# A change to a kernel

A Trainium2 kernel in raw Bass. Each change is traced through the code before it is run; then its result is given, and at the end why.

## The inputs

From the reference program:

~~~python
D_MODEL = 1024
BATCH = 1
SEQ = 512
DEPTH = 1
GRID_W = 64
MEM_LEN = 256
EPS = 1e-6
NEG_INF = -1e30
NA_HEADS = 8
NA_WIDTH = D_MODEL // 2
NA_HEAD_DIM = NA_WIDTH // NA_HEADS
NA_WIN_ROWS = 8
NA_WIN_COLS = 16
NA_QBLOCK_COLS = 16
NA_KBLOCK_COLS = NA_QBLOCK_COLS + NA_WIN_COLS
POOL_SIZES = (2, 4, 8, 16)
POOL_WIDTH = D_MODEL // 2
POOL_GROUP = POOL_WIDTH // len(POOL_SIZES)
XA_HEADS = 4
XA_WIDTH = D_MODEL // 2
XA_HEAD_DIM = XA_WIDTH // XA_HEADS
N_BRANCH = 3
IN_COLS = 3 * NA_WIDTH + POOL_WIDTH + XA_WIDTH + N_BRANCH * D_MODEL
PEER_HEADS = 8
PEER_KEYS = 128
PEER_EXPERTS = PEER_KEYS * PEER_KEYS
PEER_QDIM = 256
PEER_TOPK = 16
PEER_CHUNK = 64
kernel_name = 'hybrid_na_pool_memxattn_peer_encoder'
_drawn_inputs = setup_inputs
def setup_inputs(seed: int = 0) -> dict:
    key = jax.random.key(seed)
    ks = jax.random.split(key, 24)
    f32 = jnp.float32
    L = DEPTH
    def nrm(k, shape, scale):
        return jax.random.normal(k, shape, f32) * scale
    def gain(k, shape):
        return 1.0 + 0.05 * jax.random.normal(k, shape, f32)
    return {
        'x': nrm(ks[0], (BATCH, SEQ, D_MODEL), 1.0),
        'mem': nrm(ks[1], (BATCH, MEM_LEN, D_MODEL), 1.0),
        'mix_norm_g': gain(ks[2], (L, D_MODEL)),
        'mem_norm_g': gain(ks[3], (L, D_MODEL)),
        'w_in': nrm(ks[4], (L, D_MODEL, IN_COLS), D_MODEL ** -0.5),
        'gate_b': nrm(ks[5], (L, N_BRANCH * D_MODEL), 0.1),
        'w_mem_kv': nrm(ks[6], (L, D_MODEL, 2 * XA_WIDTH), D_MODEL ** -0.5),
        'na_q_g': gain(ks[7], (L, NA_HEAD_DIM)),
        'na_k_g': gain(ks[8], (L, NA_HEAD_DIM)),
        'na_rpb': nrm(ks[9], (L, NA_HEADS, 2 * NA_WIN_ROWS - 1, 2 * NA_WIN_COLS - 1), 0.5),
        'pool_w': nrm(ks[10], (L, len(POOL_SIZES), POOL_GROUP, POOL_GROUP), POOL_GROUP ** -0.5),
        'pool_scale': gain(ks[11], (L, POOL_WIDTH)),
        'xa_q_g': gain(ks[12], (L, XA_HEAD_DIM)),
        'xa_k_g': gain(ks[13], (L, XA_HEAD_DIM)),
        'w_branch_na': nrm(ks[14], (L, NA_WIDTH, D_MODEL), NA_WIDTH ** -0.5),
        'w_branch_pool': nrm(ks[15], (L, POOL_WIDTH, D_MODEL), POOL_WIDTH ** -0.5),
        'w_branch_xa': nrm(ks[16], (L, XA_WIDTH, D_MODEL), XA_WIDTH ** -0.5),
        'w_out': nrm(ks[17], (L, D_MODEL, D_MODEL), D_MODEL ** -0.5),
        'ffn_norm_g': gain(ks[18], (L, D_MODEL)),
        'peer_w_q': nrm(ks[19], (L, D_MODEL, PEER_HEADS * PEER_QDIM), D_MODEL ** -0.5),
        'peer_sub_keys': nrm(ks[20], (L, PEER_HEADS, 2, PEER_KEYS, PEER_QDIM // 2), (PEER_QDIM // 2) ** -0.5),
        'peer_u': nrm(ks[21], (L, PEER_EXPERTS, D_MODEL), D_MODEL ** -0.5),
        'peer_v': nrm(ks[22], (L, PEER_EXPERTS, D_MODEL), 0.5),
    }
def setup_inputs(seed=0):
    import zlib
    import numpy as np
    out = dict(_drawn_inputs(seed))
    spreads = {}
    factors = {'mem_norm_g': 3.691,
     'na_q_g': 3.702,
     'na_k_g': 3.868,
     'xa_q_g': 5.034,
     'xa_k_g': 4.423,
     'pool_scale': 3.396}
    for name, (base, spread) in spreads.items():
        noise = np.random.default_rng([zlib.crc32(name.encode()), seed]).standard_normal(out[name].shape)
        drawn = base * np.exp(spread * noise) if base else spread * noise
        out[name] = jnp.asarray(drawn.astype(out[name].dtype))
    for name, factor in factors.items():
        out[name] = (out[name] * factor).astype(out[name].dtype)
    return out
~~~

## The kernel

This version passes the check below. Parts that the changes do not touch are left out, as marked.

~~~python
import numpy as np
import concourse.bass as bass
from concourse import mybir
from concourse.alu_op_type import AluOpType as ALU
F32 = mybir.dt.float32
F32R = mybir.dt.float32r
U32 = mybir.dt.uint32
ACT = mybir.ActivationFunctionType
AX_X = mybir.AxisListType.X
P = 128
D = 1024
KD = D // P
T = 512
TT = T // P
M = 256
MT = M // P
W = 512
KW = W // P
NORM_EPS = 1e-6
MASKED = -1e30
GRID_R, GRID_C = 8, 64
# ... lines 22 to 36 left out
HALF = 512
# ... lines 38 to 44 left out
    for sem, value in waits:
# ... lines 46 to 49 left out
def bank4(bank):
    return bank[:].rearrange("p (a b) -> p a b", a=4)
N_KV, N_MIX, N_GATE, N_OUT, N_WQ = 2, 5, KD, 2, 4
FIRST_GATE = N_KV + N_MIX
FIRST_OUT = FIRST_GATE + N_GATE
FIRST_WQ = FIRST_OUT + N_OUT
LOADS = FIRST_WQ + N_WQ
PARTS = 4
NT = MT + TT
LAG = PARTS - 1
def is_gate(load):
    return FIRST_GATE <= load < FIRST_OUT
def count_pieces():
    pieces, done, ready, first = [], [], {}, []
    n = 0
    for load in range(LOADS):
        first.append(len(pieces))
        banks = MT if load < N_KV else 3 if is_gate(load) else TT
        for k in range(KD):
            pieces.append((load, k))
            if k == KD - 1:
                for i in range(banks):
# ... lines 72 to 76 left out
        if is_gate(load):
            for b in range(3):
                pieces.append((load, KD + b))
# ... lines 80 to 83 left out
PIECES, PIECE_DONE, BANK_READY, FIRST_PIECE = count_pieces()
def piece_source(mem_, p):
    load, k = PIECES[p]
    if is_gate(load):
        if k >= KD:
            return mem_["wbr_raw"][:, load % 2, (k - KD) * W:(k - KD + 1) * W]
        return mem_["wring"][:, load % 2, k * 3 * P:(k + 1) * 3 * P]
    return mem_["wring"][:, load % 2, k * W:(k + 1) * W]
def piece_loaded(eng, sem, p):
    load, k = PIECES[p]
    if k == 0:
        eng.wait_ge(sem["w_loaded"][load % 2], 16 * (load // 2 + 1))
    if k == KD:
        eng.wait_ge(sem["wbr_loaded"][load % 2], 16 * ((load - FIRST_GATE) // 2 + 1))
def round_piece(act, mem_, sem, p):
    piece_loaded(act, sem, p)
    if p >= PARTS:
        act.wait_ge(sem["pe_steps"], PIECE_DONE[p - PARTS])
    src = piece_source(mem_, p)
    act.activation(mem_["wr_part"][:, p % PARTS, 0:src.shape[1]], src, ACT.Copy).then_inc(sem["w_rounded"], 1)
def rest_of_piece(pool, mem_, sem, p):
    pool.wait_ge(sem["w_rounded"], p + 1)
    if p >= PARTS:
        pool.wait_ge(sem["pe_steps"], PIECE_DONE[p - PARTS])
    src = piece_source(mem_, p)
    n = src.shape[1]
    pool.tensor_tensor(mem_["wl_part"][:, p % PARTS, 0:n], src, mem_["wr_part"][:, p % PARTS, 0:n].bitcast(F32),
                       ALU.subtract).then_inc(sem["w_split"], 1)
def load_weights(sp, sem, mem_, io, n):
    if n >= 2:
        last = FIRST_PIECE[n - 1] - (3 if is_gate(n - 2) else 0)
# ... lines 115 to 120 stand in the diff
    return pe.matmul(out, a[1], b[0], start=False, stop=stop)
def piece_products(pe, mem_, sem, p, banks, lhs, rhs, free=None):
    load, k = PIECES[p]
    pe.wait_ge(sem["w_split"], p + 1)
    for i, bank in enumerate(banks):
        if free and k == 0:
            pe.wait_ge(sem["prod_copied"], free(i))
        last = three_passes(pe, bank, [lhs(i, n) for n in (0, 1)], [rhs(i, n) for n in (0, 1)],
                            k == 0, k == KD - 1)
        if k == KD - 1 or i == len(banks) - 1:
            last.then_inc(sem["pe_steps"], 1)
HALVES = [(0, 0), (1, 0), (0, 1), (1, 1)] + [(i, half) for i in range(MT, NT) for half in range(2)]
TILE_AT = [(0, 3), (0, 6), (1, 1), (1, 4)]
def split_turned(dve, mem_, sem, name, bank, gain, dst_r, dst_l, n):
    tmp = mem_["turned"][:, n % 2, :].rearrange("p (a b) -> p a b", a=4)
    dve.wait_ge(sem[name + "_turned"], n + 1)
    dve.tensor_tensor(tmp, bank4(bank), gain.unsqueeze(2).to_broadcast([P, 4, P]),
                      ALU.mult).then_inc(sem[name + "_gained"], 1)
    dve.wait_ge(sem[name + "_gained"], n + 1)
    dve.tensor_copy(dst_r, tmp).then_inc(sem[name + "_rounded"], 1)
    dve.wait_ge(sem[name + "_rounded"], n + 1)
    dve.tensor_tensor(dst_l, tmp, dst_r.bitcast(F32), ALU.subtract).then_inc(sem[name + "_split"], 1)
TURNS = 2 + 3 * TT
TURN_AT = [(4, 1), (4, 2), (4, 3), (4, 4), (4, 5), (4, 6), (5, 1), (5, 3), (5, 5), (5, 7),
# ... lines 145 to 154 stand in the diff
    ppad, pooled = mem_["ppad"], mem_["yT"][:, 1]
    xn = (mem_["xnr"], mem_["xnl"])
# ... lines 157 to 162 stand in the diff
        u -= XA_PAIRS
        h0 = 4 * (u % 4 // 2) + u % 2
        return True, u // 4, (h0, h0 + 2)
    def copied_before(load):
        return MT * min(load, N_KV) + TT * max(load - N_KV, 0)
    STAGES = [(MT * XA_H, XA_D), (TT * NA_H, NA_D), (TT * NA_H, NA_D), (TT * XA_H, XA_D)]
    GROUP0 = [0, 8, 40, 72]
    GAIN0 = [2 * NA_D + XA_D, 0, NA_D, 2 * NA_D]
    ROOT_AT = 4
    with nc.Block() as block:
        @block.sync
        def _(sp):
            for i in range(MT):
                sp.dma_start(x[:, i, :], io["mem"][i * P:(i + 1) * P, :]).then_inc(sem["x_loaded"][i], 16)
            sp.dma_start(mem_["consts"][:], io["consts"]).then_inc(sem["consts_loaded"], 16)
            load_weights(sp, sem, mem_, io, 0)
            for i in range(TT):
                sp.dma_start(x[:, MT + i, :], io["x"][i * P:(i + 1) * P, :]).then_inc(sem["x_loaded"][MT + i], 16)
            load_weights(sp, sem, mem_, io, 1)
            sp.dma_start(mem_["gains"][:], io["gains"]).then_inc(sem["gains_loaded"], 16)
            for n in range(2, FIRST_GATE):
                load_weights(sp, sem, mem_, io, n)
            for v in range(3):
# ... lines 186 to 197 stand in the diff
            def turn_halves(n0, count):
                for n in range(n0, n0 + count):
                    i, half = HALVES[n]
                    pe.wait_ge(sem["x_normed"], i + 1)
                    if n >= 2:
                        pe.wait_ge(sem["x_gained"], n - 1)
                    for q in range(4):
                        k = 4 * half + q
                        last = pe.transpose(bank4(turn_bank[n % 2])[:, q, :], x[:, i, k * P:(k + 1) * P], ident)
                    last.then_inc(sem["x_turned"], 1)
            def turn_heads(n):
                stage = 0 if n < 2 else 1 + (n - 2) // TT
                pe.wait_ge(sem["normed"], stage + 1)
                if n >= 2:
                    pe.wait_ge(sem["turn_copied"], n - 1)
                for q in range(4):
                    if n < 2:
                        src = kvmem[:, 0, q % 2, (2 * n + q // 2) * P:(2 * n + q // 2 + 1) * P]
                    else:
                        f = (n - 2) % TT
                        src = nraw[:, stage - 1, q, f * P:(f + 1) * P]
                    last = pe.transpose(bank4(turn_bank[n % 2])[:, q, :], src, ident)
# ... lines 220 to 222 left out
            for p in range(LAST):
                load, k = PIECES[p]
                rows = [w[:, p % PARTS, :] for w in wparts]
                free = (lambda i: copied_before(load - 1) + min(i, MT - 1 if load <= N_KV else TT) + 1) if load else None
# ... lines 227 to 230 left out
                if load < N_KV:
                    piece_products(pe, mem_, sem, p, [b[:] for b in prod_bank[0:MT]],
                                   lambda i, n: memn[n][:, k, i * P:(i + 1) * P], lambda i, n: rows[n], free)
                elif load < N_KV + 4:
                    piece_products(pe, mem_, sem, p, [b[:] for b in prod_bank],
                                   lambda i, n: xn[n][:, k, i * P:(i + 1) * P], lambda i, n: rows[n], free)
                else:
                    piece_products(pe, mem_, sem, p, [b[:] for b in prod_bank],
                                   lambda i, n: rows[n][:, i * P:(i + 1) * P], lambda i, n: xn[n][:, k, :], free)
# ... lines 240 to 244 left out
            def scores(u):
                if u == 0:
                    pe.wait_ge(sem["turn_copied"], TURNS)
                if u >= 2:
                    pe.wait_ge(sem["logits"], u - 1)
                na, i, heads = pair_of(u)
                for e, h in enumerate(heads):
                    if na:
                        rows = slice(64 * (h % 2), 64 * (h % 2) + 64)
                        lhsT = qkxT[rows, 0, h // 2, i * P:(i + 1) * P]
                        rhs = qkxT[rows, 1, h // 2, KEY0[i]:KEY0[i] + M]
                    else:
                        lhsT, rhs = qkxT[:, 2, h, i * P:(i + 1) * P], kmT[:, h, :]
                    last = pe.matmul(score_bank[u % 2][:, e * M:(e + 1) * M], lhsT, rhs, start=True, stop=True)
                last.then_inc(sem["scored"], 1)
            def turn(u):
                pe.wait_ge(sem["probs"], u + 1)
                if u >= 2:
                    pe.wait_ge(sem["probsT_copied"], u - 1)
                for q in range(4):
                    last = pe.transpose(bank4(turn_bank[u % 2])[:, q, :],
                                        mem_["prob"][:, u % 2, q * P:(q + 1) * P], ident)
                last.then_inc(sem["probsT"], 1)
            def values(u):
                pe.wait_ge(sem["probsT_copied"], u + 1)
                if u == 0:
# ... lines 271 to 278 stand in the diff
                        if na:
# ... lines 280 to 289 stand in the diff
            for s in range(PAIRS + 3):
                if s < PAIRS:
                    scores(s)
                if 0 <= s - 2 < PAIRS:
# ... lines 294 to 300 stand in the diff
                    pe.wait_ge(sem["pool_scaled"], g - 1)
                pe.matmul(pool_bank[g % 2][:], mem_["pool_w"][:, g, :], pooled[:, g, :],
                          start=True, stop=True).then_inc(sem["pool_mixed"], 1)
        @block.scalar
        def _(act):
            def square(i):
                act.wait_ge(sem["x_loaded"][i], 16)
                if i:
                    act.wait_ge(sem["x_squares"], i)
                act.activation(mem_["junk"][:], x[:, i, :], ACT.Square,
                               accum_out=mem_["ss"][:, i:i + 1]).then_inc(sem["x_squares"], 1)
                act.wait_ge(sem["x_squares"], i + 1)
                act.activation(mem_["sd"][:, i:i + 1], mem_["ss"][:, i:i + 1], ACT.Sqrt,
                               scale=1.0 / D, bias=mem_["eps"][:, 0:1]).then_inc(sem["x_roots"], 1)
            def copy_products(load):
                for i in range(MT if load < N_KV else TT):
                    act.wait_ge(sem["pe_steps"], BANK_READY[load, i])
                    src = prod_bank[i][:]
# ... lines 319 to 324 left out
                    else:
                        dst = ppad[:, i, PAD:PAD + T].rearrange("p (r c) -> p c r", c=GRID_C)
                        src = src.rearrange("p (c r) -> p c r", r=GRID_R)
                    if load == N_KV + 4 and i == 0:
                        act.wait_ge(sem["pads_cleared"], 1)
                    act.activation(dst, src, ACT.Copy).then_inc(sem["prod_copied"], 1)
                    if load == N_KV + 3:
                        act.wait_ge(sem["prod_copied"], copied_before(load) + i + 1)
                        act.sem_inc(sem["v_copied"], 1)
            def root(stage):
                n, dim = STAGES[stage]
                act.wait_ge(sem["sums"], stage + 1)
                g0 = GROUP0[stage]
                act.activation(mem_["gsd"][:, g0:g0 + n], mem_["gss"][:, g0:g0 + n], ACT.Sqrt,
                               scale=1.0 / dim, bias=mem_["eps"][:, 0:1]).then_inc(sem["roots"], 1)
            def copy_turn(n):
                act.wait_ge(sem["turn_ready"], n + 1)
                if n < 2:
                    dst = kmT[:, 2 * n:2 * n + 2, :].rearrange("p a b -> p (a b)")
                else:
                    dst = qkxT[:, (n - 2) // TT, (n - 2) % TT, :]
                act.activation(dst, turn_bank[n % 2][:], ACT.Copy).then_inc(sem["turn_copied"], 1)
            act.wait_ge(sem["eps_set"], 1)
# ... lines 348 to 355 stand in the diff
                for n, where in enumerate(TURN_AT):
                    if at == where:
                        copy_turn(n)
                if at and at[1] == KD - 1:
# ... lines 360 to 366 stand in the diff
                        act.wait_ge(sem["probsT"], s - 1)
                    for e in range(2):
                        last = act.activation(mem_["prob"][:, s % 2, e * M:(e + 1) * M],
                                              mem_["logit"][:, s % 2, e * M:(e + 1) * M], ACT.Exp,
                                              bias=mem_["nmax"][:, 2 * s + e:2 * s + e + 1], scale=1.0,
                                              accum_out=mem_["total"][:, 2 * s + e:2 * s + e + 1])
                    last.then_inc(sem["exps"], 1)
                u = s - 2
                if 0 <= u < PAIRS:
                    act.wait_ge(sem["probsT"], u + 1)
                    if u >= 2:
# ... lines 378 to 388 stand in the diff
                        src = src[rows]
# ... lines 390 to 402 stand in the diff
                    pool.memset(ppad[:], 0.0).then_inc(sem["pads_cleared"], 1)
            rows = mem_["wsum"]
            step = 0
            for g in range(4):
                pool.wait_ge(sem["prod_copied"], copied_before(N_KV + 4) + g + 1)
                src = ppad[:, g, :]
                lo, hi = 0, T + 2 * PAD
                half = 1
                for level in range(g + 1):
                    shift_lo, shift_hi = (1, 0) if level == 0 else (half // 2, half // 2)
                    lo, hi = lo + shift_lo, hi - shift_hi
                    dst = rows[:, level % 2, :]
                    pool.tensor_tensor(dst[:, lo:hi], src[:, lo - shift_lo:hi - shift_lo],
                                       src[:, lo + shift_hi:hi + shift_hi], ALU.add).then_inc(sem["pool_step"], 1)
                    step += 1
                    pool.wait_ge(sem["pool_step"], step)
                    src = dst
                    half *= 2
                w = POOL[g]
                mean = rows[:, g % 2, PAD:PAD + T]
                pool.tensor_scalar(mean, mean, 1.0 / w, None, ALU.mult).then_inc(sem["pool_step"], 1)
                step += 1
                pool.wait_ge(sem["pool_step"], step)
                for e, cols in ((0, slice(0, PAD)), (1, slice(T - PAD, T))):
                    pool.tensor_tensor(mean[:, cols], mean[:, cols], mem_["edge"][:, g, e, :],
                                       ALU.mult).then_inc(sem["pool_step"], 1)
                    step += 1
                pool.wait_ge(sem["pool_step"], step)
                pool.tensor_tensor(pooled[:, g, :].rearrange("p (c r) -> p c r", r=GRID_R),
                                   mean.rearrange("p (r c) -> p c r", c=GRID_C),
# ... lines 433 to 438 stand in the diff
            source = [kvmem[:, 0], nraw[:, 0], nraw[:, 1], nraw[:, 2]]
            need = [MT, copied_before(N_KV + 1), copied_before(N_KV + 2), copied_before(N_KV + 3)]
            def normalise_tile(i):
                dve.wait_ge(sem["x_roots"], i + 1)
                dve.reciprocal(mem_["rstd"][:, i:i + 1], mem_["sd"][:, i:i + 1]).then_inc(sem["x_rstd"], 1)
                dve.wait_ge(sem["x_rstd"], i + 1)
                dve.tensor_scalar(x[:, i, :], x[:, i, :], mem_["rstd"][:, i:i + 1], None,
                                  ALU.mult).then_inc(sem["x_normed"], 1)
            def split_half(n):
                i, half = HALVES[n]
                g, dst, t0 = (mem_["mem_g"], memn, i * P) if i < MT else (mem_["mix_g"], xn, (i - MT) * P)
                where = (slice(None), slice(4 * half, 4 * half + 4), slice(t0, t0 + P))
                split_turned(dve, mem_, sem, "x", turn_bank[n % 2], g[:, 4 * half:4 * half + 4],
                             dst[0][where], dst[1][where], n)
            def sums(s):
                n, dim = STAGES[s]
                dve.wait_ge(sem["prod_copied"], need[s])
# ... lines 456 to 496 left out
            def logits(u):
# ... lines 498 to 501 left out
                out, src = mem_["logit"][:, u % 2, :], score_bank[u % 2][:]
                if na:
                    v = VARIANT[i]
                    dve.wait_ge(sem["masked"], v + 1)
                    dve.scalar_tensor_tensor(out.rearrange("p (a b) -> p a b", a=2),
                                             src.rearrange("p (a b) -> p a b", a=2), NA_D ** -0.5,
                                             bias[:, v, heads[0]:heads[1] + 1:2, :],
                                             ALU.mult, ALU.add).then_inc(sem["logits"], 1)
                else:
                    dve.tensor_scalar(out, src, XA_D ** -0.5, None, ALU.mult).then_inc(sem["logits"], 1)
                dve.wait_ge(sem["logits"], u + 1)
                dve.tensor_reduce(mem_["nmax"][:, 2 * u:2 * u + 2], out.rearrange("p (a b) -> p a b", a=2), AX_X,
                                  ALU.max, negate=True).then_inc(sem["maxima"], 1)
            def normalise(u):
                dve.wait_ge(sem["exps"], u + 1)
                dve.reciprocal(mem_["inv"][:, 2 * u:2 * u + 2], mem_["total"][:, 2 * u:2 * u + 2]
                               ).then_inc(sem["invs"], 1)
                dve.wait_ge(sem["invs"], u + 1)
                for e in range(2):
                    p = mem_["prob"][:, u % 2, e * M:(e + 1) * M]
                    last = dve.tensor_scalar(p, p, mem_["inv"][:, 2 * u + e:2 * u + e + 1], None, ALU.mult)
                last.then_inc(sem["probs"], 1)
            for s in range(PAIRS + 1):
                if s in (0, 2, 4):
                    add_mask(s // 2)
                if s < PAIRS:
                    logits(s)
                if s >= 1:
# ... lines 530 to 541 stand in the diff
            def load_branch(cc):
                if cc >= 2:
                    sp.wait_ge(sem["w_split"], FIRST_PIECE[FIRST_GATE + cc - 1])
                sp.dma_start(mem_["wbr_raw"][:, (FIRST_GATE + cc) % 2, :], io["w_branch"][cc]
                             ).then_inc(sem["wbr_loaded"][(FIRST_GATE + cc) % 2], 16)
            for cc in range(2):
                load_branch(cc)
            for cc in range(2, N_GATE):
                load_weights(sp, sem, mem_, io, FIRST_GATE + cc)
                load_branch(cc)
            for i in range(TT):
                sp.dma_start(h[:, i, :], io["x"][i * P:(i + 1) * P, :]).then_inc(sem["h_loaded"], 16)
            for n in range(FIRST_OUT, FIRST_WQ + 2):
                load_weights(sp, sem, mem_, io, n)
        @block.gpsimd
        def _(pool):
            for p in range(START, STOP):
                rest_of_piece(pool, mem_, sem, p)
        @block.tensor
        def _(pe):
            for p in range(START, STOP):
                load, k = PIECES[p]
# ... lines 564 to 570 stand in the diff
                                   lambda b, n: rows[n][:, b * P:(b + 1) * P], lambda b, n: xn[n][:, k, :])
                elif is_gate(load):
# ... lines 573 to 583 stand in the diff
                else:
                    half = load - FIRST_OUT
                    if k == 0 and half == 0:
                        pe.wait_ge(sem["merged_split"], KD)
                        pe.wait_ge(sem["gates"], 3 * N_GATE)
                        pe.wait_ge(sem["gated"], 3 * N_GATE)
                    piece_products(pe, mem_, sem, p, [b[:] for b in bank[4 * half:4 * half + 4]],
                                   lambda i, n: merged[n][:, k, i * P:(i + 1) * P], lambda i, n: rows[n])
# ... lines 592 to 599 stand in the diff
                        job = 3 * cc + b
# ... lines 601 to 615 stand in the diff
                cc, b = divmod(job, 3)
                dve.wait_ge(sem["gates"], job + 1)
                dve.wait_ge(sem["pe_steps"], BANK_READY[FIRST_GATE + cc, 3 + b])
                dst = merged32[:, cc, :] if b == 0 else tmp[:, b - 1, :]
                if b and cc:
                    dve.wait_ge(sem["merged"], 2 * (cc - 1) + b)
                dve.tensor_tensor(dst, branch_bank[job % 2][:], gate[:, job % 4, :],
                                  ALU.mult).then_inc(sem["gated"], 1)
                dve.wait_ge(sem["gated"], job + 1)
                if b:
                    if b == 2:
                        dve.wait_ge(sem["merged"], 2 * cc + 1)
                    dve.tensor_tensor(merged32[:, cc, :], merged32[:, cc, :], dst,
                                      ALU.add).then_inc(sem["merged"], 1)
                if b == 2:
                    dve.wait_ge(sem["merged"], 2 * cc + 2)
                    dve.tensor_copy(merged[0][:, cc, :], merged32[:, cc, :]).then_inc(sem["merged_rounded"], 1)
                    dve.wait_ge(sem["merged_rounded"], cc + 1)
                    dve.tensor_tensor(merged[1][:, cc, :], merged32[:, cc, :], merged[0][:, cc, :].bitcast(F32),
                                      ALU.subtract).then_inc(sem["merged_split"], 1)
            dve.wait_ge(sem["h_loaded"], 16 * TT)
            for n in range(2 * TT):
                half, i = divmod(n, TT)
                dve.wait_ge(sem["pe_steps"], BANK_READY[FIRST_OUT + half, i])
                part = h[:, i, half * HALF:(half + 1) * HALF]
                dve.tensor_tensor(part, part, bank[4 * half + i][:], ALU.add).then_inc(sem["h_added"], 1)
def stage_query(nc, sem, mem_, io):
    bank, ident = mem_["bank"], mem_["ident"]
    turn_bank = bank[6:8]
    h = mem_["h"]
    hn, qpT = (mem_["hnr"], mem_["hnl"]), mem_["qpT"]
    wparts = (mem_["wr_part"], mem_["wl_part"])
    START, STOP = FIRST_PIECE[FIRST_WQ], FIRST_PIECE[LOADS]
    with nc.Block() as block:
        @block.sync
        def _(sp):
            sp.dma_start(mem_["keysT"][:], io["keysT"]).then_inc(sem["keys_loaded"], 16)
            for n in range(2, N_WQ):
                load_weights(sp, sem, mem_, io, FIRST_WQ + n)
            assert (LOADS - 2) % 2 == 1
            sp.wait_ge(sem["w_split"], FIRST_PIECE[LOADS - 1])
# ... lines 657 to 659 left out
        def _(pool):
            for p in range(START, STOP):
                rest_of_piece(pool, mem_, sem, p)
        @block.scalar
        def _(act):
# ... lines 665 to 672 left out
            for p in range(START, STOP + LAG):
                if p < STOP:
                    round_piece(act, mem_, sem, p)
                load, k = PIECES[p - LAG] if p - LAG >= START else (0, 0)
                if load >= FIRST_WQ and k == KD - 1:
                    for i in range(4):
                        act.wait_ge(sem["pe_steps"], BANK_READY[load, i])
                        act.activation(qpT[:, 4 * (load - FIRST_WQ) + i, :], bank[4 * ((load - FIRST_WQ) % 2) + i][:],
                                       ACT.Copy).then_inc(sem["query_copied"], 1)
# ... lines 682 to 700 left out
        def _(pe):
# ... lines 702 to 713 left out
            for p in range(START, STOP):
                load, k = PIECES[p]
                n = load - FIRST_WQ
                rows = [w[:, p % PARTS, :] for w in wparts]
                if k == 0 and n >= 2:
                    pe.wait_ge(sem["query_copied"], 4 * (n - 1))
                piece_products(pe, mem_, sem, p, [b[:] for b in bank[4 * (n % 2):4 * (n % 2) + 4]],
                               lambda i, e: rows[e][:, i * P:(i + 1) * P], lambda i, e: hn[e][:, k, :])
# ... lines 722 to 726 left out
def hidden_products(pe, mem_, sem, s, c, part=0, parts=1):
# ... lines 728 to 731 left out
    out = mem_["bank"][s][:]
    for d in range(part * KD // parts, (part + 1) * KD // parts):
# ... lines 734 to 736 left out
        last = pe.matmul(out, ul[:, s, cols], hnr[:, d, :], start=False, stop=(d == KD - 1))
    if part == parts - 1:
        last.then_inc(sem["hidden"], 1)
def round_u(act, mem_, sem, s, c, loads):
    held(act, (sem["u_loaded"][s], 16 * loads), (sem["hidden"], c + 1))
    act.activation(mem_["ur"][:, s, :], mem_["uraw"][:, s, :], ACT.Copy).then_inc(sem["u_rounded"], 1)
# ... lines 743 to 750 left out
def early_gelu(act, mem_, sem, s, c, half):
    held(act, (sem["hidden"], c + 3), (sem["hid_stored"][s], 16 * half + 16))
    act.activation(mem_["act"][:, s, :], mem_["bank"][s][:], ACT.Gelu).then_inc(sem["gelus"], 1)
# ... lines 754 to 759 left out
def stage_select(nc, sem, mem_, io):
    bank, ident = mem_["bank"], mem_["ident"]
    qpT, keysT, selT = mem_["qpT"], mem_["keysT"], mem_["selT"]
    score_bank, turn_bank = bank[2:6], bank[6]
# ... lines 764 to 769 left out
    with nc.Block() as block:
# ... lines 771 to 784 left out
        def _(pe):
            pe.sem_inc(sem["hidden"], 2)
            pe.wait_ge(sem["keys_loaded"], 16)
            for n in range(4 * TT):
                i, b = divmod(n, 4)
# ... lines 790 to 805 left out
        def _(act):
# ... lines 807 to 809 left out
            for n in range(4 * TT):
                act.wait_ge(sem["scores_ready"], n + 1)
                nc.scalar.activation(scores[:, n // 4, 4 * (n % 4):4 * (n % 4) + 4, :], bank4(score_bank[n % 4]),
                                     ACT.Copy).then_inc(sem["scores_copied"], 1)
                if n == 3:
                    act.wait_ge(sem["scores_copied"], 4)
                    nc.scalar.activation(score[:], scores[:, 0], ACT.Copy).then_inc(sem["score_ready"], 1)
            def turn(i, is_last):
                for k in range(SELECT_PRE):
                    if k == SCORE_AFTER and not is_last:
                        held(act, (sem["scores_used"], i + 1), (sem["scores_copied"], 4 * TT))
                        nc.scalar.activation(score[:], scores[:, bass.ds(i + 1, 1)].rearrange("p a f n -> p (a f) n"),
                                             ACT.Copy).then_inc(sem["score_ready"], 1)
# ... lines 823 to 829 left out
                nc.scalar.activation(selT[:, :, bass.ds(i * P, P)], bank4(turn_bank)[:, 0:3, :],
                                     ACT.Copy).then_inc(sem["turn_room"], 1)
# ... lines 832 to 835 left out
        def _(dve):
# ... lines 837 to 903 left out
            assert count[0] == PER_TILE
def stage_table(nc, sem, mem_, io):
    bank = mem_["bank"]
    table_bank = bank[2:6]
# ... lines 908 to 914 left out
    with nc.Block() as block:
# ... lines 916 to 947 left out
        def _(act):
            act.sem_inc(sem["table_room"], 4)
            with act.Fori(0, NTB // 2) as it:
                for s in range(PER):
# ... lines 952 to 962 left out
                    b, t0 = divmod(s * STEP, TB)
                    nc.scalar.activation(block_[:, b, :, t0:t0 + STEP],
                                         bank4(table_bank[s % 4]).rearrange("p t i -> p i t"),
                                         ACT.Copy).then_inc(sem["table_room"], 1)
# ... lines 967 to 978 left out
def stage_experts(nc, sem, mem_, io):
    bank = mem_["bank"]
    hid_bank, sum_bank = bank[0:2], bank[2:6]
# ... lines 982 to 998 left out
    assert LIVE_GROUPS % 2 == 0 and (GROUPS - LIVE_GROUPS) % 2 == 0
    def place(g, live):
        return g + PRE // GC if live else g - LIVE_GROUPS
    with nc.Block() as block:
# ... lines 1003 to 1048 left out
        def _(act):
            def step(g, par, k, live, edge):
# ... lines 1051 to 1059 left out
                nc.scalar.activation(vr[:, par, k, :], vraw[:, s, :], ACT.Copy).then_inc(sem["v_rounded"], 1)
# ... lines 1061 to 1068 left out
        def _(dve):
            def add_sum(j, n):
                dve.wait_ge(sem["summed"], n + 1 + TILES)
                i, half = divmod(j, 2)
# ... lines 1073 to 1105 left out
        def _(pe):
            def sum_tile(j, n, par):
                pe.wait_ge(sem["sum_room"], n + 1)
                i, half = divmod(j, 2)
                out = sum_bank[j % 4][:]
                rows, cols = slice(i * P, (i + 1) * P), slice(half * HALF, (half + 1) * HALF)
                for k in range(GC):
                    nc.tensor.matmul(out, wr[:, par, k, rows], vr[:, par, k, cols], start=(k == 0), stop=False)
                    nc.tensor.matmul(out, wr[:, par, k, rows], vl[:, par, k, cols], start=False, stop=False)
                    last = nc.tensor.matmul(out, wl[:, par, k, rows], vr[:, par, k, cols],
# ... lines 1116 to 1133 left out
def build(nc, io):
    names = """consts_loaded eps_set x_squares x_roots x_rstd x_normed x_turned x_gained x_rounded x_split
        gains_loaded pool_loaded pe_steps w_rounded w_split prod_copied v_copied vsh_loaded normed turn_ready
        turn_copied scored logits maxima exps invs probs probsT probsT_copied mixed mixed_copied pads_cleared
        pool_step pooled pool_mixed pool_scaled squares sums roots grstds scaled masked gates gated merged
        merged_rounded merged_split y_rounded y_split h_loaded h_added keys_loaded query_copied h_squares
# ... lines 1140 to 1143 left out
    sem = {n: nc.alloc_semaphore(n) for n in names}
    for n, k in (("x_loaded", NT), ("w_loaded", 2), ("wbr_loaded", 2), ("bias_loaded", 3), ("table_stored", 2),
                 ("u_loaded", 2), ("hid_stored", 2), ("hid_loaded", 2), ("v_loaded", 2), ("tab_loaded", 2)):
        sem[n] = [nc.alloc_semaphore(f"{n}{i}") for i in range(k)]
    m = {"bank": [nc.alloc_psum_tensor(f"bank{i}", [P, HALF], F32) for i in range(8)]}
    def at(kb, name, shape, dtype=F32):
        m[name] = sbuf(nc, name, shape, dtype, kb)
    at(0, "wring", [P, 2, KD * W])
    at(186, "wr_part", [P, PARTS, W], F32R)
    at(194, "wl_part", [P, PARTS, W], F32R)
# ... lines 1154 to 1168 left out
    at(32, "memnr", [P, KD, M], F32R)
    at(40, "memnl", [P, KD, M], F32R)
    at(48, "xnr", [P, KD, T], F32R)
    at(64, "xnl", [P, KD, T], F32R)
    at(80, "yT", [P, 3, KW, T])
    at(104, "nraw", [P, 3, TT, W])
    at(104, "bias", [P, 3, NA_H, M])
    at(128, "vna", [P, TT, W])
    at(136, "vsh", [P, 3, W])
    at(142, "kvmem", [P, 2, MT, W])
    at(150, "qkxT", [P, 3, KW, T])
    at(174, "kmT", [P, XA_H, M])
    at(178, "tmp", [P, TT * W])
    at(178, "logit", [P, 2, 2 * M])
    at(182, "prob", [P, 2, 2 * M])
    at(32, "ppad", [P, 4, T + 2 * PAD])
    at(40.25, "wsum", [P, 2, T + 2 * PAD])
    at(44.5, "pool_w", [P, 4, P])
    at(46.5, "stats", [P, 3 * 2 * PAIRS])
    m["nmax"], m["total"], m["inv"] = (m["stats"][:, 2 * i * PAIRS:2 * (i + 1) * PAIRS] for i in range(3))
    at(202, "gains", [P, 2 * NA_D + 2 * XA_D])
# ... lines 1190 to 1196 stand in the diff
    at(140, "merged", [P, KD, T])
    at(140, "ml", [P, KD, T], F32R)
    at(156, "gate", [P, 4, T])
    at(164, "gtmp", [P, 2, T])
    at(168, "mr", [P, KD, T], F32R)
    at(48, "hnr", [P, KD, T], F32R)
    at(64, "hnl", [P, KD, T], F32R)
    at(96, "qpT", [P, HP, T])
    at(128, "hn", [P, 2, D])
    at(136, "junk2", [P, D])
    at(140, "keysT", [P, HP, KEYS])
    at(80, "selT", [P, 3, T])
    at(86, "best", [P, HP, TOPK])
# ... lines 1210 to 1246 left out
CONSTS = [("ident", P), ("iota", P), ("edge", 4 * 2 * PAD), ("mix_g", KD), ("mem_g", KD), ("ffn_g", KD),
          ("gate_b", 3 * KD), ("pool_scale", KW), ("mask", 3 * KCOLS)]
# ... lines 1249 to 1265 left out
def rpb_windows(rpb):
    c, r = np.arange(P) // GRID_R, np.arange(P) % GRID_R
    kc, kr = np.arange(M) // GRID_R, np.arange(M) % GRID_R
# ... lines 1269 to 1274 left out
def kernel(x, mem, mix_norm_g, mem_norm_g, w_in, gate_b, w_mem_kv, na_q_g, na_k_g, na_rpb,
# ... lines 1276 to 1287 left out
    def rows(v):
# ... lines 1289 to 1295 left out
    gates = gates.reshape(KD, P, 3, KD, P).transpose(3, 1, 0, 2, 4).reshape(KD, P, KD * 3 * P)
    consts = np.concatenate([
        np.eye(P, dtype=f32), np.broadcast_to(np.arange(P, dtype=f32), (P, P)), edge, per_feature(mix_norm_g),
        per_feature(mem_norm_g), per_feature(ffn_norm_g), per_feature(gate_b), per_feature(pool_scale), mask], axis=1)
    by_column = arr(x).reshape(GRID_R, GRID_C, D).transpose(1, 0, 2).reshape(T, D)
    ins = {
# ... lines 1302 to 1304 left out
        "gains": np.concatenate([rows(na_q_g), rows(na_k_g), rows(xa_q_g), rows(xa_k_g)], axis=1),
        "bias": rpb_windows(arr(na_rpb)[0]),
        "pool_w": arr(pool_w)[0].transpose(1, 0, 2),
        "w_branch": np.stack([arr(b)[0].reshape(KW, P, KD, P) for b in (w_branch_na, w_branch_pool, w_branch_xa)])
        .transpose(3, 2, 0, 1, 4).reshape(KD, P, 3 * KW * P),
        "keysT": arr(peer_sub_keys)[0].reshape(HP, KEYS, P).transpose(2, 0, 1),
        "u": arr(peer_u)[0].reshape(KEYS, KEYS, KD, P).transpose(1, 3, 2, 0).reshape(KEYS, P, D),
# ... lines 1312 to 1318 left out
    io = {n: nc.dram_tensor(f"in_{n}", a.shape, F32, kind="ExternalInput").ap() for n, a in ins.items()}
    io["w"] = [io[f"w{n}"] for n in range(LOADS)]
    io["out"] = nc.dram_tensor("out_h", (T, D), F32, kind="ExternalOutput").ap()
    io["hid"] = nc.dram_tensor("hidden_spilled", (PRE, P, T), F32, kind="Internal").ap()
    io["table"] = nc.dram_tensor("table_spilled", (P, NTB, KEYS * TB), F32, kind="Internal").ap()
# ... lines 1324 to 1327 left out
~~~

## The check

Each version is built for the chip and then run in the instruction-level simulator with its race detector on. The run must end, and the outputs must be finite and agree with the reference within bounds. A version can fail by a data race, a semaphore race, a deadlock, NaN or inf, wrong values, a read of memory that it has not written, or a refusal by the build. The simulator fills memory that was never written with NaN and refuses most reads of bytes that still belong to an earlier tile. The race detector takes semaphore waits and drains, with what follows from them, as order. Queue order serves between TensorE's matmuls and transposes, except in the row-tile case below; on another engine it does not order a compute instruction's write after an earlier compute instruction's read, whatever the distance. It also counts as data races, when nothing orders them, two engines on one PSUM bank and 32-partition quadrant, reads included; two matmuls from different row tiles of one tiling mode into one bank and quadrant; and two Pool instructions in which different Q7 cores both read or both write the same 16 partitions, the cores being counted from each operand's start partition. A wait on an engine's compute instruction covers its earlier compute instructions. Most reads of SBUF or PSUM bytes last written under another tensor's name are refused, padding included.

## Change 1, to the kernel above

~~~diff
--- before.py
+++ after.py
@@ -115,6 +115,8 @@
         sp.wait_ge(sem["w_split"], last)
     src = io["w"][n]
     sp.dma_start(mem_["wring"][:, n % 2, 0:src.shape[1]], src).then_inc(sem["w_loaded"][n % 2], 16)
+def gate_banks(bank, cc):
+    return [bank[1:4], [bank[0], bank[4], bank[5]]][cc % 2]
 def three_passes(pe, out, a, b, start, stop):
     pe.matmul(out, a[0], b[0], start=start, stop=False)
     pe.matmul(out, a[0], b[1], start=False, stop=False)
@@ -145,10 +147,12 @@
            (6, 1), (6, 3), (6, 5), (6, 7)]
 XA_PAIRS = TT * XA_H // 2
 PAIRS = XA_PAIRS + NJ * NA_H // 2
+GATE_EVERY = 3
 def stage_attend(nc, sem, mem_, io):
     bank, ident = mem_["bank"], mem_["ident"]
     prod_bank, turn_bank, score_bank = bank[0:4], bank[4:6], bank[6:8]
-    out_bank, pool_bank = bank[0:2], bank[2:4]
+    out_bank, pool_bank = bank[0], bank[6:8]
+    gate_bank = gate_banks(bank, 0)
     x = mem_["xbuf"]
     nraw, kvmem, vna, vsh = mem_["nraw"], mem_["kvmem"], mem_["vna"], mem_["vsh"]
     qkxT, kmT, yT, bias = mem_["qkxT"], mem_["kmT"], mem_["yT"], mem_["bias"]
@@ -157,6 +161,7 @@
     memn = (mem_["memnr"], mem_["memnl"])
     wparts = (mem_["wr_part"], mem_["wl_part"])
     LAST = FIRST_PIECE[FIRST_GATE]
+    assert KD == LAG + 5
     def pair_of(u):
         if u < XA_PAIRS:
             return False, u // 2, (2 * (u % 2), 2 * (u % 2) + 1)
@@ -186,12 +191,12 @@
                 sp.wait_ge(sem["turn_ready"], 2 + TT * (v + 1))
                 sp.dma_start(bias[:, v], io["bias"][:, v]).then_inc(sem["bias_loaded"][v], 16)
                 if v == 0:
+                    load_weights(sp, sem, mem_, io, FIRST_GATE)
                     sp.dma_start(mem_["pool_w"][:], io["pool_w"]).then_inc(sem["pool_loaded"], 16)
             sp.wait_ge(sem["v_copied"], TT)
             sp.dma_start(vsh[0:64, :, :], vna[64:128, 0:3, :]).then_inc(sem["vsh_loaded"], 16)
             sp.dma_start(vsh[64:128, :, :], vna[0:64, 1:4, :]).then_inc(sem["vsh_loaded"], 16)
-            for n in (FIRST_GATE, FIRST_GATE + 1):
-                load_weights(sp, sem, mem_, io, n)
+            load_weights(sp, sem, mem_, io, FIRST_GATE + 1)
             sp.wait_ge(sem["vsh_loaded"], 32)
         @block.tensor
         def _(pe):
@@ -271,8 +276,8 @@
                     pe.wait_ge(sem["prod_copied"], copied_before(FIRST_GATE))
                 if u == XA_PAIRS:
                     pe.wait_ge(sem["vsh_loaded"], 32)
-                if u >= 2:
-                    pe.wait_ge(sem["mixed_copied"], u - 1)
+                if u >= 1:
+                    pe.wait_ge(sem["mixed_copied"], u)
                 na, i, heads = pair_of(u)
                 for e, h in enumerate(heads):
                     for q in range(2):
@@ -280,10 +285,10 @@
                             cols = slice(h * NA_D, (h + 1) * NA_D)
                             k0 = KEY0[i] // P + q
                             v = vna[:, k0, cols] if KEY0[i] % P == 0 else vsh[:, k0, cols]
-                            out = out_bank[u % 2][64 * (h % 2):64 * (h % 2) + 64, e * P:(e + 1) * P]
+                            out = out_bank[64 * (h % 2):64 * (h % 2) + 64, e * P:(e + 1) * P]
                         else:
                             v = kvmem[:, 1, q, h * P:(h + 1) * P]
-                            out = out_bank[u % 2][:, e * P:(e + 1) * P]
+                            out = out_bank[:, e * P:(e + 1) * P]
                         last = pe.matmul(out, v, mem_["probT"][:, u % 2, (2 * e + q) * P:(2 * e + q + 1) * P],
                                          start=(q == 0), stop=(q == 1))
                 last.then_inc(sem["mixed"], 1)
@@ -294,7 +299,16 @@
                     turn(s - 2)
                 if 0 <= s - 3 < PAIRS:
                     values(s - 3)
+                k, off = divmod(s, GATE_EVERY)
+                if off == 1 and k < KD:
+                    p = LAST + k
+                    if k == 0:
+                        pe.wait_ge(sem["prod_copied"], copied_before(FIRST_GATE))
+                    rows = [w[:, p % PARTS, :] for w in wparts]
+                    piece_products(pe, mem_, sem, p, [b[:] for b in gate_bank],
+                                   lambda b, n: rows[n][:, b * P:(b + 1) * P], lambda b, n: xn[n][:, k, :])
             pe.wait_ge(sem["pool_loaded"], 16)
+            pe.wait_ge(sem["logits"], PAIRS)
             for g in range(4):
                 pe.wait_ge(sem["pooled"], g + 1)
                 if g >= 2:
@@ -348,8 +362,7 @@
             for i in range(MT):
                 square(i)
             for p in range(LAST + LAG):
-                if p < LAST:
-                    round_piece(act, mem_, sem, p)
+                round_piece(act, mem_, sem, p)
                 if 1 <= p <= TT:
                     square(MT + p - 1)
                 at = PIECES[p - LAG] if p >= LAG else None
@@ -360,7 +373,7 @@
                     copy_products(at[0])
                 if at and at[1] == ROOT_AT and N_KV <= at[0] < N_KV + 4:
                     root(at[0] - N_KV)
-            for s in range(PAIRS + 4):
+            for s in range(PAIRS + 3):
                 if s < PAIRS:
                     act.wait_ge(sem["maxima"], s + 1)
                     if s >= 2:
@@ -378,11 +391,11 @@
                         act.wait_ge(sem["mixed"], u - 1)
                     act.activation(mem_["probT"][:, u % 2, :], turn_bank[u % 2][:],
                                    ACT.Copy).then_inc(sem["probsT_copied"], 1)
-                u = s - 4
+                u = s - 3
                 if 0 <= u < PAIRS:
                     act.wait_ge(sem["mixed"], u + 1)
                     na, i, heads = pair_of(u)
-                    src = out_bank[u % 2][:, 0:2 * P].rearrange("p (a b) -> p a b", a=2)
+                    src = out_bank[:, 0:2 * P].rearrange("p (a b) -> p a b", a=2)
                     if na:
                         rows = slice(64 * (heads[0] % 2), 64 * (heads[0] % 2) + 64)
                         dst = yT[rows, 0, heads[0] // 2:heads[0] // 2 + 2, i * P:(i + 1) * P]
@@ -390,13 +403,16 @@
                     else:
                         dst = yT[:, 2, heads[0]:heads[0] + 2, i * P:(i + 1) * P]
                     act.activation(dst, src, ACT.Copy).then_inc(sem["mixed_copied"], 1)
+                k, off = divmod(s, GATE_EVERY)
+                if off == 1 and k + LAG < KD:
+                    round_piece(act, mem_, sem, LAST + LAG + k)
             for g in range(4):
                 act.wait_ge(sem["pool_mixed"], g + 1)
                 act.activation(yT[:, 1, g, :], pool_bank[g % 2][:], ACT.Copy,
                                scale=mem_["pool_scale"][:, g:g + 1]).then_inc(sem["pool_scaled"], 1)
         @block.gpsimd
         def _(pool):
-            for p in range(LAST):
+            for p in range(LAST + LAG):
                 rest_of_piece(pool, mem_, sem, p)
                 if p == FIRST_PIECE[N_KV + 1]:
                     pool.wait_ge(sem["pe_steps"], BANK_READY[N_KV - 1, MT - 1])
@@ -433,6 +449,8 @@
                                    ppad[:, g, PAD:PAD + T].rearrange("p (r c) -> p c r", c=GRID_C),
                                    ALU.subtract).then_inc(sem["pooled"], 1)
                 pool.wait_ge(sem["pooled"], g + 1)
+                rest_of_piece(pool, mem_, sem, LAST + LAG + g)
+            rest_of_piece(pool, mem_, sem, LAST + LAG + 4)
         @block.vector
         def _(dve):
             tmp = mem_["tmp"]
@@ -530,12 +548,12 @@
                     normalise(s - 1)
 def stage_merge(nc, sem, mem_, io):
     bank = mem_["bank"]
-    gate_bank, branch_bank = bank[0:6], bank[6:8]
+    branch_bank = bank[6:8]
     xn = (mem_["xnr"], mem_["xnl"])
     y32, y = mem_["yT"], (mem_["yr"], mem_["yl"])
     gate, merged32, merged, h = mem_["gate"], mem_["merged"], (mem_["mr"], mem_["ml"]), mem_["h"]
     wparts = (mem_["wr_part"], mem_["wl_part"])
-    START, STOP = FIRST_PIECE[FIRST_GATE], FIRST_PIECE[FIRST_WQ]
+    START, STOP = FIRST_PIECE[FIRST_GATE] + KD, FIRST_PIECE[FIRST_WQ]
     with nc.Block() as block:
         @block.sync
         def _(sp):
@@ -564,7 +582,7 @@
                 cc = load - FIRST_GATE
                 rows = [w[:, p % PARTS, :] for w in wparts]
                 if is_gate(load) and k < KD:
-                    banks = gate_bank[3 * (cc % 2):3 * (cc % 2) + 3]
+                    banks = gate_banks(bank, cc)
                     if k == 0 and cc >= 2:
                         pe.wait_ge(sem["gates"], 3 * (cc - 1))
                     piece_products(pe, mem_, sem, p, [b[:] for b in banks],
@@ -573,11 +591,11 @@
                     b = k - KD
                     job = 3 * cc + b
                     pe.wait_ge(sem["w_split"], p + 1)
-                    if cc == 0:
-                        pe.wait_ge(sem["y_split"], b + 1)
                     if job >= 2:
                         pe.wait_ge(sem["gated"], job - 1)
                     for q in range(KW):
+                        if cc == 0:
+                            pe.wait_ge(sem["y_split"], KW * b + q + 1)
                         last = three_passes(pe, branch_bank[job % 2][:], [r[:, q * P:(q + 1) * P] for r in rows],
                                             [t[:, b, q, :] for t in y], q == 0, q == KW - 1)
                     last.then_inc(sem["pe_steps"], 1)
@@ -592,8 +610,11 @@
         @block.scalar
         def _(act):
             for p in range(START, STOP):
+                load, k = PIECES[p]
+                if p < START + 3:
+                    for q in range(KW):
+                        act.activation(y[0][:, k - KD, q], y32[:, k - KD, q], ACT.Copy).then_inc(sem["y_rounded"], 1)
                 round_piece(act, mem_, sem, p)
-                load, k = PIECES[p]
                 if is_gate(load) and k == KD + 2:
                     cc = load - FIRST_GATE
                     for b in range(3):
@@ -601,15 +622,15 @@
                         act.wait_ge(sem["pe_steps"], BANK_READY[load, b])
                         if job >= 4:
                             act.wait_ge(sem["gated"], job - 3)
-                        act.activation(gate[:, job % 4, :], gate_bank[3 * (cc % 2) + b][:], ACT.Sigmoid,
+                        act.activation(gate[:, job % 4, :], gate_banks(bank, cc)[b][:], ACT.Sigmoid,
                                        bias=mem_["gate_b"][:, b * KD + cc:b * KD + cc + 1],
                                        scale=1.0).then_inc(sem["gates"], 1)
         @block.vector
         def _(dve):
-            for b in range(3):
-                dve.tensor_copy(y[0][:, b], y32[:, b]).then_inc(sem["y_rounded"], 1)
-                dve.wait_ge(sem["y_rounded"], b + 1)
-                dve.tensor_tensor(y[1][:, b], y32[:, b], y[0][:, b].bitcast(F32),
+            for n in range(3 * KW):
+                b, q = divmod(n, KW)
+                dve.wait_ge(sem["y_rounded"], n + 1)
+                dve.tensor_tensor(y[1][:, b, q], y32[:, b, q], y[0][:, b, q].bitcast(F32),
                                   ALU.subtract).then_inc(sem["y_split"], 1)
             tmp = mem_["gtmp"]
             for job in range(3 * N_GATE):
@@ -1190,7 +1211,7 @@
     at(205.375, "gss", [P, 88])
     at(205.75, "gsd", [P, 88])
     at(206.125, "grstd", [P, 88])
-    at(186, "probT", [P, 2, 2 * M])
+    at(142, "probT", [P, 2, 2 * M])
     at(80, "yl", [P, 3, KW, T], F32R)
     at(104, "yr", [P, 3, KW, T], F32R)
     at(128, "wbr_raw", [P, 2, 3 * KW * P])
~~~

### Trace

1. Hunks in order.
- `gate_banks(bank, cc)`: even cc uses banks 1, 2, 3; odd cc uses banks 0, 4, 5.
- `stage_attend`: `out_bank` becomes bank 0 alone, `pool_bank` becomes banks 6 and 7 (the score banks), and gate 0 accumulates in banks 1 to 3.
- sync: load 7 (FIRST_GATE) goes out after bias 0; load 8 stays after `vsh`.
- PE `values`: it now waits `mixed_copied` >= u from u = 1. Gate pieces 56 to 63 are woven in at s = 3k+1. A wait on `logits` is added before pooling.
- ACT: rounds pieces 56 to 58 in the projection loop and 59 to 63 at s = 3k+1; mixed copies lag 3 instead of 4.
- Pool: splits 56 to 58, then 59+g after group g, then 63.
- `stage_merge`: START becomes 64; y rounding moves to ACT in 12 parts, and the y split is per q.
- `probT` moves from 186 KB to 142 KB.

2. Piece numbers. Loads 0 to 6 have 8 pieces each, so FIRST_PIECE[7] = 56 = LAST. Gate load 7 has pieces 56 to 63, then branch pieces 64 to 66; FIRST_PIECE[8] = 67. START = 56+8 = 64, the first branch piece. The assert `KD == LAG + 5` reads 8 = 3+5. PE still issues pieces in PIECES order, so `pe_steps` counts and BANK_READY keep their meaning.

3. Load 7 moved earlier. It lands in `wring` slot 1, last used by load 5. `load_weights` waits `w_split` >= FIRST_PIECE[6] = 48, so Pool has read all of load 5, and ACT's reads precede through `w_rounded`. Could sync deadlock? It has waited for `turn_ready` 6, met around (4,6). Pieces up to 47 need neither bias nor `pool_w`, so the wait is met. ACT waits `w_loaded[1]` >= 64: loads 1, 3, 5, 7. Load 5 had been consumed before load 7 was issued, so the increments cannot mix. Load 8 waits 56, all of load 6 in slot 0.

4. ACT at p = 56, 57, 58. `round_piece` waits PIECE_DONE[52], [53], [54], all load 6. Could PE need an ACT action placed later? PE's turns 10 to 13 are tied to (6,1), (6,3), (6,5), (6,7) by ACT's list; the PE hook is left out. Turn 12 needs `turn_copied` 11, from turn 10 copied at p = 52. Turn 13 needs 12, copied at p = 54. PE reaches 54 without ACT's p = 58, so the loop closes. Pool's 56 to 58 wait only for the same steps and `w_rounded`.

5. Attention loop. XA_PAIRS = 8. NJ is defined out of sight, but `i` indexes the four T tiles, so 24 pairs follow; PE and ACT then run s = 0..26. PE gate piece k is at s = 1, 4, ..., 22. ACT rounds 59+k at s = 1, 4, 7, 10, 13.
- s = 1: ACT's 59 waits PIECE_DONE[55], done. PE's 56 waits `w_split` 57, done early.
- s = 4: ACT's 60 waits PIECE_DONE[56], issued by PE at s = 1.
- s = 10: PE's piece 59 needs `w_split` 60, from Pool after group 0, with ACT's rounding at s = 1.
- s = 13: ACT's 63 waits PIECE_DONE[59], from PE s = 10. PE's 63 comes at s = 22.
Pool's group needs only `prod_copied` for load 6 and its own steps, and its 59+g waits point to earlier trips. No cycle.

6. The single out bank. PE trip s runs values(s-3), which waits `mixed_copied` >= s-3. ACT copies pair s-4 on trip s-1 after `mixed` >= s-3, produced by PE trip s-1. For s = 4: values(1) needs one copy, made by ACT at s = 3 after values(0) at PE s = 3. ACT's exp(4) needs `probsT` 3, from PE turn(2), placed before values(1). DVE normalise(2) needs `exps` 3, from ACT s = 2. The last trip, s = 26, handles pair 23 on both engines. Thus PE never writes bank 0 while ACT reads it.

7. Bank 1 to 3 and bank 0 first use. Gate piece 0 waits `prod_copied` >= copied_before(7) = 4+20 = 24, after ACT has read all product banks; values(0) has the same wait. The gate group spans many other matmuls; does another start clear its bits? The PSUM page of the Trainium skill limits the clearing to the bank written, and `turn_bank` is 4:6, `score_bank` 6:8, out is 0. No other matmul touches 1 to 3.

8. Pool products in banks 6 and 7. DVE reads the scores in `logits`, whose completion increments `logits`; `pe.wait_ge(sem["logits"], PAIRS)` covers all 24 reads. The wait also orders the 64-row score matmuls before the full-row pooling matmul, since DVE waited on them before reading. The line of that DVE wait is among those left out, but is needed by the unchanged scheme. From g = 2 the `pool_scaled` wait covers ACT reads.

9. `wr_part` and `probT`. `wr_part` is 186..194, `wl_part` 194..202; `prob` ends at 186. Old `probT` at 186 would have struck live parts. New `probT` is 2*512*4 = 4096 bytes, 142..146. `kvmem` is 142..150; half 0 (2*512*4 = 4096) is exactly 142..146. Is half 0 dead? Its last reads are turns 0 and 1 on PE, and scores(0) waits `turn_copied` 14; ACT writes `probT` after `probsT` 1. DVE's work on half 0 precedes through `normed`. `values` reads `kvmem[:, 1]`, 146..150, untouched. Both halves of `probT` are written whole before being read, and rewrites wait `mixed` >= u-1.

10. Ring of four parts. ACT rewriting slot p%4 waits PIECE_DONE[p-4]; PE's matmul waited on `w_split`, so Pool's read is included. Gate operands `xn` at 48..80: `ppad` with two rows of `wsum` ends below 44.5, `pool_w` at 46.5, stats at about 47.1. They survive.

11. Merge start. At p = 64, 65, 66 ACT emits four `y_rounded` copies for b = 0, 1, 2, then rounds. DVE waits n+1, then overwrites `y32[b, q]` with `yl` in place; ACT's read of it is finished by that semaphore. PE waits `y_split` KW*b+q+1, at most 12, and DVE's wait carries ACT's `yr` writes. An ACT Copy into F32R is the same form as `round_piece`. Could ACT and PE block each other? Rounding 64 to 66 needs PIECE_DONE[60] to [62], from the previous block. Gate jobs 0 to 2 follow p = 66, whose banks are ready; PE job 2 waits `gated` 1, which needs gate job 0 and all 12 splits, both ahead. Piece 68 waits PIECE_DONE[64], which is free of it.

12. Gate banks later. cc = 1 takes 0, 4, 5, free after the attend block. cc = 2 rewrites 1 to 3 after `gates` >= 3; cc = 3 after 6. ACT reads through the same `gate_banks`. Out products over 0 to 7 wait `gates` and `gated` 24. Load 9 waits 67-3 = 64 in `w_split`, met. Branch banks 6, 7 are apart.

13. Forecast. No fault was found. The riskiest accesses are pooling in the score banks, closed by `pe.wait_ge(sem["logits"], PAIRS)`, and `probT` over `kvmem[:, 0]`, closed by ACT's wait for `probsT` 1 before it writes `probT`. The version is expected to pass; the remaining doubt lies in left-out lines such as the PE turn hooks.

Verdict before the run: it passes the check (chance of passing: 89 in 100).

### Result

The version passed the check.

## Why change 1 passed

A near version failed with a data race:

~~~text
PsumBankConflict: PSUM bank conflict (core 0): PE WRITE(bank1) and the earlier Activation READ(bank1) both use PSUM bank 1, partitions 0-31, and nothing orders them: the earlier instruction is Activation instruction #111 and engine PE is only synchronized with Activation instructions through #109.
Prior Instruction I-1673 : ACT Activation wait:S[pe_steps]>=71 out=[dt.float32@ppad_76_set+536:[[2112, 128], [1, 64], [64, 8]]] in=[dt.float32@bank1_set:[[512, 128], [1, 512]], 0, 1, 0] func=ActivationFunctionType.Copy  update:S[prod_copied]++1
[cut]
~~~

From that version to this one (the hunks that bear on the fault; 5 others are left out):

~~~diff
--- before.py
+++ after.py
@@ -303,4 +303,6 @@
                 if off == 1 and k < KD:
                     p = LAST + k
+                    if k == 0:
+                        pe.wait_ge(sem["prod_copied"], copied_before(FIRST_GATE))
                     rows = [w[:, p % PARTS, :] for w in wparts]
                     piece_products(pe, mem_, sem, p, [b[:] for b in gate_bank],
~~~

The easiest place to break is gate piece 56, the first write to `gate_bank`, banks 1 to 3. PE issues it at s = 1, two trips before values(0). Those banks still held load 6's products, which ACT copies into `ppad`.

The other waits on the way do not cover these copies. `scores(0)` waits `turn_copied` for 14, and copy_turn(13) precedes load 6's `copy_products` on ACT. `w_split` 57 follows from ACT's rounding at p = 56, while those copies come at p = 58. The gate call of `piece_products` passes no `free`.

The added line `pe.wait_ge(sem["prod_copied"], copied_before(FIRST_GATE))` waits for 24, hence for every product copy.

The near version lacks it. Its message names PE writing bank1 against ACT's Copy of bank1 into `ppad`, `pe_steps`>=71: 62 steps before load 6, 7 for its first seven pieces, bank 0 ready at 70 and bank 1 at 71. PE was synchronised only through #109, likely copy_turn(13), and the read is #111. The PE instruction is not named; it is likely piece 56's first matmul.

The message supplies the deciding rule: two engines on one PSUM bank and quadrant need an order. The Trainium skill's PSUM page calls the same pairing a hardware error. This pass settles nothing about the chip.

The trace in hindsight. Step 7 decided it: it quotes the `prod_copied` wait, counts 4+20 = 24 and says ACT has by then read all product banks. That is the line whose absence failed in the near version, though step 13 ranked the pooling banks and `probT` as riskier.

Step 4 (PE turn hooks), step 5 (NJ, hence 24 pairs) and step 8 (DVE's wait in `logits`) rested on left-out lines. The pass settles those doubts for the simulator only.

To carry over. When a new accumulation is woven early into a loop and takes PSUM banks that another engine was still emptying, check that the first matmul waits for the last of those reads; a wait on earlier work of that engine does not cover them.
